# A change to a kernel

A Trainium2 kernel in Tile. Each change is traced through the code before it is run; then its result is given, and at the end why.

## The inputs

From the reference program:

~~~python
D_MODEL = 1024
BATCH = 1
SEQ = 512
DEPTH = 2
N_MIXERS = 3
N_SSD_LAYERS = (DEPTH + 2) // N_MIXERS
N_S5_LAYERS = (DEPTH + 1) // N_MIXERS
N_DSA_LAYERS = DEPTH // N_MIXERS
NORM_EPS = 1e-6
FFN_DIM = 2816
SSD_INNER = 2 * D_MODEL
SSD_HEAD_DIM = 64
SSD_HEADS = SSD_INNER // SSD_HEAD_DIM
SSD_GROUPS = 8
SSD_HEADS_PER_GROUP = SSD_HEADS // SSD_GROUPS
SSD_STATE = 128
SSD_CONV = 4
SSD_CONV_DIM = SSD_INNER + 2 * SSD_GROUPS * SSD_STATE
SSD_PROJ = SSD_INNER + SSD_CONV_DIM + SSD_HEADS
SCAN_CHUNK_MAX = 256
S5_GROUP_WIDTH = 16
S5_GROUPS = D_MODEL // S5_GROUP_WIDTH
S5_STATE = 64
ATTN_HEADS = 16
ATTN_HEAD_DIM = D_MODEL // ATTN_HEADS
IDX_HEADS = 8
IDX_DIM = 64
TOPK_MAX = 256
QUERY_BLOCK = 128
ROPE_THETA = 10000.0
DSA_Q = ATTN_HEADS * ATTN_HEAD_DIM
DSA_PROJ = DSA_SPLITS[-1] + IDX_HEADS
kernel_name = "hybrid_ssd_s5_dsa_macaron"
~~~

The reference program's inputs, by name, type and shape:

~~~text
x: float32 [1, 512, 1024]
ffn1_norm: float32 [2, 1024]
ffn1_w_in: float32 [2, 1024, 5632]
ffn1_w_out: float32 [2, 2816, 1024]
mix_norm: float32 [2, 1024]
ffn2_norm: float32 [2, 1024]
ffn2_w_in: float32 [2, 1024, 5632]
ffn2_w_out: float32 [2, 2816, 1024]
ssd_in_proj: float32 [1, 1024, 6176]
ssd_conv_w: float32 [1, 4, 4096]
ssd_conv_b: float32 [1, 4096]
ssd_dt_bias: float32 [1, 32]
ssd_a_log: float32 [1, 32]
ssd_d: float32 [1, 32]
ssd_gate_norm: float32 [1, 2048]
ssd_out_proj: float32 [1, 2048, 1024]
s5_b_re: float32 [1, 64, 64, 16]
s5_b_im: float32 [1, 64, 64, 16]
s5_c_re: float32 [1, 64, 16, 64]
s5_c_im: float32 [1, 64, 16, 64]
s5_lam_re: float32 [1, 64, 64]
s5_lam_im: float32 [1, 64, 64]
s5_log_step: float32 [1, 64]
s5_d: float32 [1, 1024]
s5_glu_w: float32 [1, 1024, 2048]
s5_glu_b: float32 [1, 2048]
dsa_in_proj: float32 [0, 1024, 1736]
dsa_out_proj: float32 [0, 1024, 1024]
final_norm: float32 [1024]
~~~

## The kernel

This version passes the check below. Parts that the changes do not touch are left out, as marked.

~~~python
import math
from contextlib import ExitStack
import concourse.bass as bass
import concourse.tile as tile
from concourse import mybir
from concourse.masks import make_identity
from concourse._compat import with_exitstack
F32 = mybir.dt.float32
F32R = mybir.dt.float32r
I32 = mybir.dt.int32
AF = mybir.ActivationFunctionType
OP = mybir.AluOpType
AX = mybir.AxisListType
T = 512
D = 1024
KD = 8
FF = 2816
FT = 22
# ... lines 19 to 22 left out
MAN = {mybir.EngineType.PE}
STAGES = ["f1_0", "ssd", "f2_0", "f1_1", "s5", "f2_1"]
@with_exitstack
def trunk_kernel(ctx, tc, x, ffn1_norm, ffn1_w_in, ffn1_w_out, mix_norm, ffn2_norm, ffn2_w_in, ffn2_w_out,
# ... lines 27 to 30 left out
    V, S, G, PE = nc.vector, nc.scalar, nc.gpsimd, nc.tensor
    const = ctx.enter_context(tc.tile_pool(name="const", bufs=1))
    wpool = ctx.enter_context(tc.tile_pool(name="wpool", bufs=3))
    hpool = ctx.enter_context(tc.tile_pool(name="hpool", bufs=8))
    work = ctx.enter_context(tc.tile_pool(name="work", bufs=2))
    psum = ctx.enter_context(tc.tile_pool(name="psum", bufs=4, space=bass.MemoryType.PSUM))
    dram = ctx.enter_context(tc.tile_pool(name="dram", bufs=1, space=bass.MemoryType.DRAM))
    def mm_ps():
        return psum.tile([128, 512], F32, tag="mm", name="mm", bufs=4)
    def aux_ps():
        return psum.tile([128, 512], F32, tag="aux", name="aux", bufs=4)
    def paced(dst, src):
        tc.keep_in_program_order(nc.sync.dma_start(dst, src))
    def rows_ap(src, r0, n, w=128):
        return bass.AP(tensor=src.tensor, offset=src.offset + r0 * w, ap=[[w, n], [1, w]])
# ... lines 46 to 56 left out
    xT = [const.tile([128, T], F32, name=f"xT{d}") for d in range(KD)]
    pre_es, xin_es = ExitStack(), ExitStack()
    pre = pre_es.enter_context(tc.tile_pool(name="pre0", bufs=2))
    xin = xin_es.enter_context(tc.tile_pool(name="xin", bufs=1))
    xt4 = xin.tile([128, 4, D], F32, name="xt4")
    def x_in(j, eng):
        js = slice(j * 256, j * 256 + 256)
        tc.keep_in_program_order(eng.dma_start(xt4[:, :, js], x[0].rearrange("(t p) d -> p t d", p=128)[:, :, js]))
    vrow = [xin.tile([n, 128], F32, name=f"vrow{i}") for i, n in enumerate((104, 128, 18, 16))]
    cols = [const.tile([128, v.shape[0]], F32, name=f"cols{i}") for i, v in enumerate(vrow)]
    C = {"f1": (3, 0), "cw": (1, 0), "sd": (2, 0), "dtb": (2, 16), "al": (2, 17)}
    def cols_of(i):
        n = vrow[i].shape[0]
        p = aux_ps()
        PE.transpose(p[:, :n], vrow[i], ident[0:n, 0:n])
# ... lines 72 to 76 left out
    for nm, src, n in (("mix", mix_norm, 16), ("f2", ffn2_norm, 16), ("fin", final_norm, 8),
                       ("gn", ssd_gate_norm, 16), ("cb", ssd_conv_b, 32), ("gb", s5_glu_b, 16)):
        G.dma_start(vrow[0][r:r + n], rows_ap(src, 0, n))
        C[nm] = (0, r)
        r += n
    G.dma_start(vrow[1], rows_ap(ssd_conv_w, 0, 128))
    sdr = xin.tile([16, 2], F32, name="sdr")
    G.dma_start(sdr, rows_ap(ssd_d, 0, 16, 2))
    for i, src in enumerate((ssd_dt_bias, ssd_a_log)):
        G.dma_start(vrow[2][16 + i:17 + i].rearrange("a (q h) -> a q h", q=4),
                    bass.AP(tensor=src.tensor, offset=src.offset, ap=[[32, 1], [0, 4], [1, 32]]))
# ... lines 88 to 91 left out
    def col(nm, j=0, n=1):
        i, r0 = C[nm]
        return cols[i][:, r0 + j:r0 + j + n]
    def both(*fs):
        return lambda: [f() for f in fs]
    def newton_rsqrt(ps4, n, scale):
        v = work.tile([128, 16], F32, name="nw_v")[:, :n]
        hv = work.tile([128, 16], F32, name="nw_h")[:, :n]
        y = work.tile([128, 16], F32, name="nw_y")[:, :n]
        a = work.tile([128, 16], F32, name="nw_a")[:, :n]
        V.tensor_scalar(v, ps4, scale, EPS, op0=OP.mult, op1=OP.add)
        V.tensor_scalar(hv, v, -0.5, None, op0=OP.mult)
        V.tensor_scalar(a.bitcast(I32), v.bitcast(I32), 1, None, op0=OP.logical_shift_right)
        V.tensor_scalar(y.bitcast(I32), a.bitcast(I32), -1, 0x5f3759df, op0=OP.mult, op1=OP.add)
        for _ in range(3):
# ... lines 107 to 110 left out
    def compact_sum(accs, p=None, first=True, last=True):
        p = p or aux_ps()
        for i, acc in enumerate(accs):
            for c in range(4):
                for q in range(4):
                    PE.matmul(p[q * 32:(q + 1) * 32, c:c + 1], acc[:, c * 128 + q * 32:c * 128 + q * 32 + 32],
                              ones[:, 0:1], start=first and i == 0 and c == 0, stop=last and i == len(accs) - 1,
                              skip_group_check=True)
        return p
    def bcast_rows(y4):
        p = aux_ps()
        for c in range(4):
            PE.transpose(p[:, c * 128:(c + 1) * 128], y4[:, c:c + 1].to_broadcast([128, 128]), ident)
        return p
    class Prep:
        def __init__(self, kind, gain, sink=None):
            self.kind, self.gain, self.sink = kind, gain, sink
            self.H, self.L = [None] * KD, [None] * KD
            self.acc = None
            self.later = []
        def square(self, d):
            sq = work.tile([128, T], F32, name="sq")
            S.activation(sq, xT[d], AF.Square)
            if d == 0:
                self.acc = work.tile([128, T], F32, name="acc", bufs=1)
                V.tensor_copy(self.acc, sq)
            elif d < KD - 1:
                V.tensor_tensor(self.acc, self.acc, sq, op=OP.add)
            else:
                self.sq = sq
        def take(self, d):
            g = col(self.gain[0], self.gain[1] + d)
            if self.kind == "hilo":
                h = hpool.tile([128, T], F32R, name="hH")
                S.activation(h, xT[d], AF.Copy, scale=g)
                lo = hpool.tile([128, T], F32R, name="hL")
                V.scalar_tensor_tensor(lo, xT[d], g, h.bitcast(F32), op0=OP.mult, op1=OP.subtract)
                self.H[d], self.L[d] = h, lo
                self.square(d)
            else:
                self.square(d)
                self.later.append(self.sink(d, g))
        def sums(self):
            self.ps = compact_sum([self.acc, self.sq])
        def flush(self):
            while self.later:
                self.later.pop(0)()
# ... lines 158 to 164 stand in the diff
        i = (eng or nc.sync).dma_start(st, src.rearrange("(k p) c -> p k c", p=128))
        return st, i
    def load_w(src, kt, eng=None):
        return split_w(fetch_w(src, kt, eng)[0], kt)
    def split_w(st, kt):
        hi = wpool.tile([128, KD, 128], F32R, name="whi", bufs=3)[:, :kt]
        S.copy(hi, st)
        lo = wpool.tile([128, KD, 128], F32R, name="wlo", bufs=3)[:, :kt]
        V.tensor_tensor(lo, st, hi.bitcast(F32), op=OP.subtract)
        return hi, lo
    def proj(ps, w, H, L, first=True, last=True):
        hi, lo = w
        n = len(H)
        for k in range(n):
            PE.matmul(ps, hi[:, k], H[k], start=first and k == 0, stop=False)
            PE.matmul(ps, hi[:, k], L[k], start=False, stop=False)
            PE.matmul(ps, lo[:, k], H[k], start=False, stop=last and k == n - 1)
    def ffn(pr, w_in, w_out, nxt, fill=(), ready=(), done=(), pad=0):
        fill, ready, done = list(fill), list(ready), list(done)
        def pop():
            if fill:
                fill.pop(0)()
        with tc.tile_pool(name="ffn", bufs=2) as fp:
            if pad:
                fp.tile([128, pad // 4], F32, name="pad", bufs=1)
            for a, b in PARTS:
                AH, AL = [], []
                for f in range(a, b):
                    if done:
                        pg, pu = done.pop(0)
                    else:
                        pg, pu = mm_ps(), mm_ps()
                        wg = ready.pop(0) if ready else load_w(w_in[:, f * 128:(f + 1) * 128], KD)
                        proj(pg, wg, pr.H, pr.L)
                        if f == 0:
                            pr.sums()
                        wu = ready.pop(0) if ready else load_w(w_in[:, FF + f * 128:FF + (f + 1) * 128], KD)
                        proj(pu, wu, pr.H, pr.L)
                        if f == 0:
                            pr.finish()
                    gt = fp.tile([128, T], F32, name="gt")
                    V.tensor_tensor(gt, pg, pr.rbc, op=OP.mult)
                    S.activation(gt, gt, AF.Silu)
                    up = fp.tile([128, T], F32, name="up")
                    V.tensor_tensor(up, pu, pr.rbc, op=OP.mult)
                    V.tensor_tensor(up, up, gt, op=OP.mult)
                    ah = fp.tile([128, T], F32R, name="ah", bufs=8)
                    S.copy(ah, up)
                    al = fp.tile([128, T], F32R, name="al", bufs=8)
                    V.tensor_tensor(al, up, ah.bitcast(F32), op=OP.subtract)
                    AH.append(ah)
                    AL.append(al)
                    pop()
                for d in range(KD):
                    po = mm_ps()
                    proj(po, load_w(w_out[a * 128:b * 128, d * 128:(d + 1) * 128], b - a), AH, AL)
                    V.scalar_tensor_tensor(xT[d], po, 0.5, xT[d], op0=OP.mult, op1=OP.add)
                    if b == FT:
                        nxt.flush()
                        nxt.take(d)
                    pop()
            while fill:
                fill.pop(0)()
        nxt.flush()
# ... lines 229 to 234 stand in the diff
            sc = es.enter_context(tc.tile_pool(name="ssdc", bufs=1))
            sp = es.enter_context(tc.tile_pool(name="ssd", bufs=2))
            sp.tile([128, 24], F32, name="pad", bufs=1)
            def dec2():
                m = sp.tile([128, 2, T], F32, name="dec")
                return m[:, 0], m[:, 1]
            wd = wpool.tile([128, KD, 128], F32, name="wst", bufs=4)
            nc.sync.dma_start(wd[:, :, 0:32], w_in[:, 6144:6176].rearrange("(k p) c -> p k c", p=128))
            for q in range(1, 4):
                G.tensor_copy(wd[:, :, q * 32:(q + 1) * 32], wd[:, :, 0:32])
            pd = mm_ps()
            proj(pd, split_w(wd, KD), pr.H, pr.L)
            pr.sums()
            pf = mm_ps()
            proj(pf, load_w(w_in[:, 4096:4224], KD), pr.H, pr.L)
            pr.finish()
            v = sp.tile([128, T], F32, name="y")
            V.tensor_tensor(v, pd, pr.rbc, op=OP.mult)
            V.tensor_scalar(v, v, col("dtb"), None, op0=OP.add)
            ax, ex = dec2()
            V.scalar_tensor_tensor(ax, v, -1.0, v, op0=OP.mult, op1=OP.max)
            S.activation(ex, ax, AF.Exp, scale=-1.0)
            w1 = sp.tile([128, T], F32, name="cv")
            V.tensor_scalar(w1, ex, 1.0, None, op0=OP.add)
            ln = sp.tile([128, T], F32, name="y")
            S.activation(ln, w1, AF.Ln)
            rw, dt = dec2()
            S.activation(rw, ln, AF.Exp, scale=-1.0)
            V.scalar_tensor_tensor(w1, w1, -1.0, ex, op0=OP.add, op1=OP.subtract)
            V.tensor_tensor(w1, w1, rw, op=OP.mult)
            V.scalar_tensor_tensor(dt, v, 0.0, ln, op0=OP.max, op1=OP.add)
            V.tensor_tensor(dt, dt, w1, op=OP.subtract)
            acol = sc.tile([128, 1], F32, name="acol")
            S.activation(acol, col("al"), AF.Exp)
            V.tensor_scalar(acol, acol, -1.0, None, op0=OP.mult)
# ... lines 270 to 291 left out
            def cs_rows(dst, h, parts):
                n = dst.shape[-1]
                G.dma_start(dst, bass.AP(tensor=d_cs.tensor, offset=d_cs.offset + h * T + T - n,
                                         ap=[[0, parts]] + [[T, k] for k in dst.shape[1:-1]] + [[1, n]]))
# ... lines 296 to 299 left out
            def dt_tok():
                ptk = aux_ps()
                for c in range(4):
                    PE.transpose(ptk[:, c * 128:(c + 1) * 128], pack[:, c * 128:(c + 1) * 128], ident)
                V.tensor_copy(tok.rearrange("p a b -> p (a b)"), ptk)
                pds = aux_ps()
                PE.matmul(pds[:, :128], ones[0:32], dd.rearrange("p a b -> p (a b)"), start=True, stop=True)
                V.tensor_copy(decS.rearrange("p a b -> p (a b)"), pds[:, :128])
            def conv(ct):
                c0 = 2048 + ct * 128
                p = pf
                if ct != 16:
                    p = mm_ps()
                    proj(p, load_w(w_in[:, c0:c0 + 128], KD), pr.H, pr.L)
                raws.append(raws.pop(0))
                raw = raws[0]
                V.tensor_tensor(raw[:, 4:], p, pr.rbc, op=OP.mult)
                cv = sp.tile([128, T], F32, name="cv")
                S.activation(cv, raw[:, 1:T + 1], AF.Copy, scale=col("cw", ct))
                for j in range(1, 4):
                    V.scalar_tensor_tensor(cv, raw[:, 1 + j:T + 1 + j], col("cw", j * 32 + ct), cv, op0=OP.mult,
                                           op1=OP.add)
                return cv
            def silu(cv, ct, nm):
                o = sp.tile([128, T], F32, name=nm)
                S.activation(o, cv, AF.Silu, bias=col("cb", ct))
                return o
            raws = [sc.tile([128, T + 4], F32, name=f"raw{i}") for i in range(2)]
            for raw in raws:
# ... lines 329 to 331 left out
            def pop():
                if pend:
                    pend.pop(0)()
            def out_rows(a, b, last=False):
                for d in range(KD):
                    po = mm_ps()
                    proj(po, load_w(w_out[a * 128:b * 128, d * 128:(d + 1) * 128], b - a), YH[a:b], YL[a:b])
                    V.tensor_tensor(xT[d], po, xT[d], op=OP.add)
                    if last:
                        nxt.take(d)
                    pop()
            def gate(ct, nm):
                p = mm_ps()
                proj(p, load_w(w_in[:, ct * 128:(ct + 1) * 128], KD), pr.H, pr.L)
                z = sp.tile([128, T], F32, name="cv")
                V.tensor_tensor(z, p, pr.rbc, op=OP.mult)
                sz = sp.tile([128, T], F32, name=nm)
                S.activation(sz, z, AF.Silu)
                return sz
            def scan(g, BT, CT, XS, SZ):
                st = {}
                def head():
                    pcb = aux_ps()
                    for c in range(4):
                        s = slice(c * 128, (c + 1) * 128)
                        PE.matmul(pcb[:, s], BT[:, s], CT[:, s], start=True, stop=True)
                    st["cb"] = sp.tile([128, T], F32, name="cb", bufs=1)
                    S.copy(st["cb"], pcb)
                    dtx = sp.tile([128, 4, 256], F32, name="dtx", bufs=1)
                    wx = sp.tile([128, 3, 256], F32, name="wx", bufs=1)
                    for c2 in range(2):
                        px = aux_ps()
                        for c in range(2):
                            for e in range(2):
                                PE.transpose(px[:, c * 256 + e * 128:c * 256 + e * 128 + 128],
                                             XS[e][:, (2 * c2 + c) * 128:(2 * c2 + c + 1) * 128], ident)
                        pv = px.rearrange("p (c h k) -> p c h k", c=2, h=4)
                        for dst, o in ((wx, 64), (dtx, 0)):
                            n = min(2, dst.shape[1] - 2 * c2)
                            V.tensor_tensor(dst[:, 2 * c2:2 * c2 + n].rearrange("p c (h k) -> p c h k", h=4), pv[:, :n],
                                            tok[:, 2 * c2:2 * c2 + n, o + 4 * g:o + 4 * g + 4][:, :, :, None]
                                            .to_broadcast([128, n, 4, 64]), op=OP.mult)
                    pbt = aux_ps()
                    for c in range(3):
                        s = slice(c * 128, (c + 1) * 128)
                        PE.transpose(pbt[:, s], BT[:, s], ident)
                    btok = sp.tile([128, 384], F32, name="btok", bufs=1)
                    S.copy(btok, pbt[:, :384])
                    st["dtx"], st["wx"], st["bt"] = dtx, wx, btok
                def states():
                    SS = [None] * 4
                    pst = [aux_ps() for _ in range(2)]
# ... lines 384 to 422 left out
                def outp(e):
# ... lines 424 to 431 left out
                    for c in range(4):
                        for hh in range(2):
                            s = slice(c * 128, (c + 1) * 128)
                            k0 = (2 * e + hh) * 64
# ... lines 436 to 457 left out
                def sums():
                    with tc.high_priority(4000):
                        norm()
# ... lines 461 to 464 left out
            fin = []
            for g in range(NG):
                BT = silu(conv(16 + g), 16 + g, "BT")
                pop()
                CT = silu(conv(24 + g), 24 + g, "CT")
                pop()
                XS, SZ = [], []
# ... lines 472 to 480 left out
                head, pend, last = scan(g, BT, CT, XS, SZ)
# ... lines 482 to 485 left out
                fin = [last]
# ... lines 487 to 493 left out
    s5 = {}
    def s5_setup(pp, part):
        if part == 0:
            s5["H"] = dram.tile([128, 64, 128], F32, name="d_H")
            s5["P"] = dram.tile([128, 64, 256], F32, name="d_P")
            s5["t"] = [dram.tile([128, 2, 8, 64], F32, name=f"d_t{i}") for i in range(8)]
            s5["dT"] = const.tile([16, 64], F32, name="p_dT")
        d_H, d_P, d_t = s5["H"], s5["P"], s5["t"]
        st = {}
        def sm(nm, n=64):
# ... lines 504 to 525 left out
            G.dma_start(st["step"], bass.AP(tensor=s5_log_step.tensor, offset=s5_log_step.offset,
                                               ap=[[0, 128], [1, 64]]))
# ... lines 528 to 579 left out
        def lam():
            lr, li, step = st["lr"], st["li"], st["step"]
            expf(step, step)
            yield
            a, th, n, s, sh, c = sm("a"), sm("th"), sm("n"), sm("s"), sm("sh"), sm("c")
# ... lines 585 to 650 left out
            for nm, e in (("ER", ER), ("EI", EI)):
                st[nm] = pp.tile([128, 64, 8], F32, name="p_r" + nm, bufs=1)
# ... lines 653 to 657 left out
            s5["rho"] = const.tile([128, 64], F32, name="rho")
# ... lines 659 to 753 left out
        def save(names):
            for nm in names:
                s5[nm] = dram.tile(list(st[nm].shape), F32, name="d_" + nm)
# ... lines 757 to 780 left out
    def s5_sink(d, g):
        hp = s5["up"].tile([128, 8, 64], F32, name="s5u")
        S.activation(hp.rearrange("p q k -> p k q"), xT[d].rearrange("p (k q) -> p k q", q=8), AF.Copy, scale=g)
        if "u" not in s5:
            s5["u"] = [dram.tile([128, 8, 64], F32, name=f"d_u{i}") for i in range(KD)]
# ... lines 786 to 790 left out
    def in_ops(i):
        if i not in s5_in:
            sp = s5["op"]
            U = sp.tile([128, 8, 64], F32, name="U", bufs=4)
            H = sp.tile([128, 8, 128], F32, name="opH", bufs=2)
            nc.sync.dma_start(H, s5["H"][:, gs8(i)])
            nc.sync.dma_start(U, s5["u"][i].rearrange("(g c) q k -> (c q) g k", c=16))
            tb = sp.tile([128, 2, 8, 64], F32, name="tb", bufs=3)
            nc.sync.dma_start(tb, s5["t"][i])
            s5_in[i] = U, H, tb
        return s5_in[i]
    def out_ops(i, h):
        if (i, h) not in s5_out:
            P_ = s5["op"].tile([128, 4, 256], F32, name="opP", bufs=5)
            nc.sync.dma_start(P_, s5["P"][:, i * 8 + h * 4:i * 8 + h * 4 + 4])
# ... lines 806 to 809 left out
    def glu_cols(j):
        c0 = (j % 2) * D + (j // 2) * 128
        return s5_glu_w[0, :, c0:c0 + 128]
    def res_w(j):
        st = wpool.tile([128, KD, 128], F32, name="wst", bufs=4)
        nc.sync.dma_start(st, glu_cols(j).rearrange("(k p) c -> p k c", p=128))
        hi = [hpool.tile([128, 4, 128], F32R, tag="hH", name="hH") for _ in range(2)]
        lo = [hpool.tile([128, 4, 128], F32R, tag="hL", name="hL") for _ in range(2)]
        for i in range(2):
            S.copy(hi[i], st[:, 4 * i:4 * i + 4])
            V.tensor_tensor(lo[i], st[:, 4 * i:4 * i + 4], hi[i].bitcast(F32), op=OP.subtract)
        res[j] = (hi, lo)
    def s5_stage(pr, nxt):
        with ExitStack() as es:
            sp = es.enter_context(tc.tile_pool(name="s5", bufs=2))
            rm = s5["op"].tile([128, 4, 16], F32, name="rm", bufs=1)
            V.tensor_tensor(rm, kmask[:, None, :].to_broadcast([128, 4, 16]),
                            pr.y4[:, :, None].to_broadcast([128, 4, 16]), op=OP.mult)
            p = aux_ps()
            PE.matmul(p[:, 0:64], qsel, rm.rearrange("p a b -> p (a b)"), start=True, stop=True)
            rL = s5["op"].tile([128, 64], F32, name="rL", bufs=1)
            V.tensor_copy(rL, p[:, 0:64])
            GH, GL = [None] * KD, [None] * KD
            def scan(i):
                U, W, tb = in_ops(i)
                V.tensor_tensor(U, U, rL[:, None, :].to_broadcast([128, 8, 64]), op=OP.mult)
                rh = sp.tile([128, 8, 64], F32, name="rh", bufs=1)
                G.memset(rh[:, :, 0:1], 0.0)
                G.tensor_copy(rh[:, :, 1:], s5["rho"][:, gs8(i)][:, :, None].to_broadcast([128, 8, 63]))
                pb = aux_ps()
                for g in range(8):
                    s = slice(g * 64, g * 64 + 64)
                    for hf in range(2):
                        m = slice(hf * 64, hf * 64 + 64)
                        PE.matmul(pb[m, s], W[:, g, m], U[:, g], start=True, stop=True)
                z1 = sp.tile([128, T], F32, name="z1", bufs=1)
                z2 = sp.tile([128, 8, 64], F32, name="z2")
                S.copy(fl(z2)[0:64], pb[64:128])
                S.copy(fl(z2)[64:128], pb[0:64])
# ... lines 849 to 855 left out
                G.memset(v1[:, :, 0:1], 0.0)
                S.copy(v2[0:64, :, 1:64], z[64:128, :, 0:63])
                S.copy(v2[64:128, :, 1:64], z[0:64, :, 0:63])
                V.tensor_tensor(v1[:, :, 1:64], z[:, :, 0:63], tb[:, 0, :, 0:63], op=OP.mult)
                V.tensor_tensor(v2[:, :, 1:64], v2[:, :, 1:64], tb[:, 1, :, 0:63], op=OP.mult)
                V.tensor_tensor(v1[:, :, 1:64], v1[:, :, 1:64], v2[:, :, 1:64], op=OP.subtract)
                return U, v1
            def mix(i, ins, gy):
                for h in range(2):
                    py = aux_ps()
                    for w, first in ((128, True), (0, False)):
                        for g in range(4):
                            for e in range(2):
                                PE.matmul(py[e * 64:e * 64 + 64, g * 128:g * 128 + 128], ins[e][0 if first else 1][:, h * 4 + g],
                                          out_ops(i + e, h)[:, g, w:w + 128], start=first and g == 0,
                                          stop=not first and g == 3, skip_group_check=True)
                    S.activation(gy[:, :, h * 4:h * 4 + 4].rearrange("p q g c -> p g q c"),
                                 py.rearrange("p (g q c) -> p g q c", g=4, q=8), AF.Gelu_apprx_tanh)
            def channels(i, gy):
# ... lines 875 to 877 left out
                for h in range(2):
                    pt = aux_ps()
                    for q in range(4):
                        PE.transpose(pt[:, q * 128:q * 128 + 128], gy[:, h * 4 + q].rearrange("p g c -> p (g c)"), ident)
                    pv = pt.rearrange("p (q e k) -> p q e k", q=4, e=2)
                    for e in range(2):
                        gh, gl = [t_[i + e][:, h * 256:h * 256 + 256].rearrange("p (q k) -> p q k", q=4) for t_ in (GH, GL)]
                        S.copy(gh, pv[:, :, e])
                        V.tensor_tensor(gl, pv[:, :, e], gh.bitcast(F32), op=OP.subtract)
            rps = [mm_ps() for _ in range(2 * NR)]
            def glu_k(i):
                for j in range(2 * NR):
                    hi, lo = res[j]
                    proj(rps[j], (hi[i // 4][:, i % 4:i % 4 + 1], lo[i // 4][:, i % 4:i % 4 + 1]), GH[i:i + 1],
                         GL[i:i + 1], first=i == 0, last=i == KD - 1)
            def glu_out(d, pv, pg):
                sg = sp.tile([128, T], F32, tag="z2", name="sg")
                S.activation(sg, pg, AF.Sigmoid, bias=col("gb", 8 + d))
                V.scalar_tensor_tensor(sg, pv, col("gb", d), sg, op0=OP.add, op1=OP.mult)
                xv = xT[d].rearrange("p (k q) -> p q k", q=8)
                V.tensor_tensor(xv, xv, sg.rearrange("p (q k) -> p q k", q=8), op=OP.add)
                nxt.take(d)
            ins = {}
            for i in range(0, KD + 2, 2):
                if i < KD:
# ... lines 903 to 905 left out
                    mix(i - 2, ins[i - 2], gy)
                if i >= 4:
                    glu_k(i - 4)
                    glu_k(i - 3)
                if i:
                    channels(i - 2, gy)
            p0, w0 = aux_ps(), load_w(glu_cols(2 * NR), KD, eng=G)
            n0 = KD - 2
            proj(p0, [w_[:, :n0] for w_ in w0], GH[:n0], GL[:n0], last=False)
            for i in (KD - 2, KD - 1):
                glu_k(i)
            proj(p0, [w_[:, n0:] for w_ in w0], GH[n0:], GL[n0:], first=False)
            for d in range(NR):
                glu_out(d, rps[2 * d], rps[2 * d + 1])
            for d in range(NR, KD):
                pp = []
                for j in (2 * d, 2 * d + 1):
                    if j == 2 * NR:
                        pp.append(p0)
                        continue
                    pp.append(aux_ps() if d in (2, 3) else mm_ps())
                    proj(pp[-1], load_w(glu_cols(j), KD, eng=G), GH, GL)
                glu_out(d, *pp)
    fin = {}
    def fin_sink(d, g):
        if "o" not in fin:
            fin["o"] = fin["p"].tile([128, 4, D], F32, name="fo", bufs=1)
        xg = fin["p"].tile([128, T], F32, name="xg")
        S.activation(xg, xT[d], AF.Copy, scale=g)
        def rows():
            p = aux_ps()
            for t in range(4):
                PE.transpose(p[:, t * 128:(t + 1) * 128], xg[:, t * 128:(t + 1) * 128], ident)
            V.tensor_copy(fin["o"][:, :, d * 128:(d + 1) * 128], p.rearrange("p (t c) -> p t c", t=4))
        return rows
# ... lines 941 to 947 stand in the diff
        if st == "s5":
            s5["op"] = op_es.enter_context(tc.tile_pool(name="s5op", bufs=2))
            s5["up"] = up_es.enter_context(tc.tile_pool(name="s5u", bufs=2))
            return Prep("s5", ("mix", 8), s5_sink)
        L = int(st[-1])
        return Prep("hilo", (st[:2], 8 * L))
    stages = list(STAGES)
    stages.append(None)
    prep = prep_for(stages[0])
    pre0 = s5_setup(pre, 0)
    wq = []
    def first_w(j, eng):
        c0 = (j % 2) * FF + (j // 2) * 128
        st_, ins = fetch_w(ffn1_w_in[0][:, c0:c0 + 128], KD, eng)
        tc.keep_in_program_order(ins)
        wq.append(st_)
    first_w(0, nc.sync)
    x_in(1, nc.sync)
    first_w(1, nc.sync)
    x_in(2, nc.sync)
    x_in(3, nc.sync)
    first_w(2, nc.sync)
    first_w(3, nc.sync)
    done = [(mm_ps(), mm_ps()) for _ in range(2)]
    with tc.manual_schedule(engines={mybir.EngineType.Activation, mybir.EngineType.DVE, mybir.EngineType.PE}):
        xps, w = {}, {}
        def turn(d):
            xps[d] = aux_ps()
            for t in range(4):
                PE.transpose(xps[d][:, t * 128:(t + 1) * 128], xt4[:, t, d * 128:(d + 1) * 128], ident)
        def split_x(d):
            p, g = xps[d], col(prep.gain[0], prep.gain[1] + d)
            prep.H[d] = hpool.tile([128, T], F32R, name="hH")
            S.activation(prep.H[d], p, AF.Copy, scale=g)
            prep.L[d] = hpool.tile([128, T], F32R, name="hL")
            V.scalar_tensor_tensor(prep.L[d], p, g, prep.H[d].bitcast(F32), op0=OP.mult, op1=OP.subtract)
        def part(i, j, k, n=1):
            proj(done[i][j], [w_[:, k:k + n] for w_ in w[2 * i + j]], prep.H[k:k + n], prep.L[k:k + n], first=k == 0,
                 last=k + n == KD)
        S.activation(warm, ones[:, 0:1], AF.Copy, scale=ones[:, 0:1])
        cols_of(3)
        def keep_x(d):
            if d % 2:
                S.copy(xT[d], xps[d])
            else:
                V.tensor_copy(xT[d], xps[d])
# ... lines 994 to 999 left out
        w[0] = split_w(wq[0], KD)
# ... lines 1001 to 1005 left out
        part(0, 0, 0, 2)
        w[1] = split_w(wq[1], KD)
        part(0, 0, 2, 2)
# ... lines 1009 to 1011 left out
        part(0, 1, 0, 4)
# ... lines 1013 to 1015 left out
        w[2] = split_w(wq[2], KD)
        part(0, 0, 4, 2)
        part(0, 1, 4, 2)
        part(0, 0, 6, 2)
        for d in range(KD - 1):
            prep.square(d)
        w[3] = split_w(wq[3], KD)
        part(0, 1, 6, 2)
        part(1, 0, 0, KD)
        prep.square(KD - 1)
        prep.sums()
        part(1, 1, 0, 4)
        prep.finish()
        part(1, 1, 4, 4)
        first_w(4, nc.sync)
        ready = [split_w(wq[4], KD)]
        late_cols()
    xin_es.close()
    ffns = [s for s in stages[:-1] if s[0] == "f"]
    s5_pre = []
    if "s5" in stages:
        before = [s for s in stages[:stages.index("s5")] if s[0] == "f"]
        s5_pre = before[-3:-1]
    for i, s in enumerate(stages[:-1]):
        pr, prep = prep, prep_for(stages[i + 1])
        nxt = prep
        if s == "ssd":
            with tc.manual_schedule(engines=MAN):
                ssd(pr, nxt)
        elif s == "s5":
            with tc.manual_schedule(engines=MAN):
                s5_stage(pr, nxt)
            op_es.close()
        else:
            L = int(s[-1])
            wi, wo = (ffn1_w_in, ffn1_w_out) if s[:2] == "f1" else (ffn2_w_in, ffn2_w_out)
            if s in s5_pre[:1]:
                ffn(pr, wi[L], wo[L], nxt, fill=pre0, ready=ready, done=done, pad=224)
                pre_es.close()
            elif s in s5_pre:
                with tc.tile_pool(name="pre1", bufs=2) as pp:
                    ffn(pr, wi[L], wo[L], nxt, fill=s5_setup(pp, 1))
            elif stages[i + 1] == "s5":
                fill = [lambda: None] * 46
                for j in range(2):
                    for h in range(2):
                        fill[24 + 4 * h + 2 * j] = lambda j=j, h=h: out_ops(j, h)
                for j in range(2):
                    fill[40 + 2 * j] = lambda j=j: in_ops(j)
                fill[44] = lambda: out_ops(2, 0)
                for j in range(2 * NR):
                    fill[39 + 2 * j] = lambda j=j: res_w(j)
# ... lines 1068 to 1074 stand in the diff
        else:
            S.activation(fin["o"][:, t], fin["o"][:, t], AF.Copy, scale=prep.y4[:, t:t + 1])
        (nc.sync, nc.scalar)[t % 2].dma_start(out[0, t * 128:(t + 1) * 128, :], fin["o"][:, t])
_INS = ["x", "ffn1_norm", "ffn1_w_in", "ffn1_w_out", "mix_norm", "ffn2_norm", "ffn2_w_in", "ffn2_w_out",
        "ssd_in_proj", "ssd_conv_w", "ssd_conv_b", "ssd_dt_bias", "ssd_a_log", "ssd_d", "ssd_gate_norm",
        "ssd_out_proj", "s5_b_re", "s5_b_im", "s5_c_re", "s5_c_im", "s5_lam_re", "s5_lam_im", "s5_log_step", "s5_d",
        "s5_glu_w", "s5_glu_b", "final_norm"]
_OUTS = [((1, 512, 1024), "float32")]
def kernel(**inputs):
    import numpy as _np
    import concourse.bacc as _bacc
    import concourse.tile as _tile
    from concourse import mybir as _mybir
    from concourse.bass_utils import run_bass_kernel_spmd as _run
    nc = _bacc.Bacc("TRN2", target_bir_lowering=False, num_devices=1)
    arrays, args = {}, []
    for name in _INS:
        a = _np.ascontiguousarray(inputs[name])
        arrays[f"in_{name}_dram"] = a
        args.append(nc.dram_tensor(f"in_{name}_dram", a.shape, _mybir.dt.from_np(a.dtype), kind="ExternalInput").ap())
    for i, (shape, dtype) in enumerate(_OUTS):
        dt = _mybir.dt.from_np(_np.dtype(dtype))
        args.append(nc.dram_tensor(f"out_{i}_dram", shape, dt, kind="ExternalOutput").ap())
    with _tile.TileContext(nc, schedule_with_timeline_sim=True) as tc:
        trunk_kernel(tc, *args)
    r = _run(nc, [arrays], core_ids=[0])
    return r.results[0]["out_0_dram"]
~~~

## The check

Each version is built for the chip and then run in the instruction-level simulator with its race detector on. The run must end, and the outputs must be finite and agree with the reference within bounds. A version can fail by a data race, a semaphore race, a deadlock, NaN or inf, wrong values, a read of memory that it has not written, or a refusal by the build. The simulator fills memory that was never written with NaN and refuses most reads of bytes that still belong to an earlier tile. Tile gives a tile its slot at its first write; tiles of one tag take their slots in the order in which the code first writes them, while other ready work may be reordered; a deadlock over slots is found when the kernel is built.

## Change 1, to the kernel above

~~~diff
--- before.py
+++ after.py
@@ -158,7 +158,7 @@
         def finish(self):
             self.y4 = newton_rsqrt(self.ps[:, 0:4], 4, 1.0 / D)
             if self.kind == "hilo":
-                self.rbc = work.tile([128, T], F32, name="rbc")
+                self.rbc = work.tile([128, T], F32, name="rbc", bufs=1)
                 S.copy(self.rbc, bcast_rows(self.y4))
     def fetch_w(src, kt, eng=None):
         st = wpool.tile([128, KD, 128], F32, name="wst", bufs=4)[:, :kt]
@@ -229,6 +229,289 @@
         if nxt.kind != "hilo":
             nxt.sums()
             nxt.finish()
+    def accumulate(dst, src):
+        G.dma_start(dst, src, accum_op=OP.add)
+    ALL = {mybir.EngineType.PE, mybir.EngineType.Activation, mybir.EngineType.DVE, mybir.EngineType.Pool,
+           mybir.EngineType.SP}
+    def ffn7(pr, w_in, w_out, nxt, parts, fill=(), late=None):
+        fill = list(fill)
+        c0, c1 = slice(0, 256), slice(256, 512)
+        items, at = [], {}
+        def add(key, src, kt):
+            at[key] = len(items)
+            items.append((src, kt))
+        for p, (a, b) in enumerate(parts):
+            for f in range(a, b):
+                add(("g", f), w_in[:, f * 128:(f + 1) * 128], KD)
+                if p == 0:
+                    add(("u", f), w_in[:, FF + f * 128:FF + (f + 1) * 128], KD)
+            for d in range(KD):
+                add((p, d), w_out[a * 128:b * 128, d * 128:(d + 1) * 128], b - a)
+        raws, whole = [], {}
+        def fetch_to(j):
+            while len(raws) < min(j + 1, len(items)):
+                raws.append(fetch_w(*items[len(raws)])[0])
+        def split(j):
+            if j < len(items) and j not in whole:
+                fetch_to(j)
+                whole[j] = split_w(raws[j], items[j][1])
+        sevens = list(range(parts[0][1], FT))
+        es = ExitStack()
+        fp = es.enter_context(tc.tile_pool(name="ffn7", bufs=max(b - a for a, b in parts)))
+        es7 = ExitStack()
+        sv = es7.enter_context(tc.tile_pool(name="seven", bufs=2, side="right"))
+        TH, TL = [None] * 4, [None] * 4
+        def pop():
+            if fill:
+                fill.pop(0)()
+        def build(k):
+            st = {}
+            g0, g1 = col(pr.gain[0], pr.gain[1] + k), col(pr.gain[0], pr.gain[1] + k + 4)
+            def parts_of_u():
+                n = st["n"] = sv.tile([128, 4, 256], F32, tag="ut", name="tn", bufs=4)
+                for i, c in ((1, c0), (0, c1)):
+                    V.scalar_tensor_tensor(n[:, i], xT[k][:, c], g0, pr.rbc[:, c], op0=OP.mult, op1=OP.mult)
+            def parts_of_v():
+                n = st["n"]
+                t = st["t"] = sv.tile([128, 4, 256], F32, tag="ut", name="tt", bufs=4)
+                V.scalar_tensor_tensor(n[:, 2:4].rearrange("p j c -> p (j c)"), xT[k + 4], g1, pr.rbc, op0=OP.mult,
+                                       op1=OP.mult)
+                V.tensor_tensor(t[:, 1], n[:, 1], n[:, 0], op=OP.subtract)
+            def sums():
+                n, t = st["n"], st["t"]
+                V.tensor_tensor(t[:, 3], n[:, 3], n[:, 0], op=OP.subtract)
+                V.scalar_tensor_tensor(t[:, 2], t[:, 1], -1.0, n[:, 3], op0=OP.mult, op1=OP.subtract)
+                V.scalar_tensor_tensor(t[:, 0], t[:, 2], -1.0, n[:, 2], op0=OP.mult, op1=OP.subtract)
+            def halves(j0, j1, src):
+                if TH[k] is None:
+                    TH[k] = sv.tile([128, 7, 256], F32R, name="th", bufs=4)
+                    TL[k] = sv.tile([128, 7, 256], F32R, name="tl", bufs=4)
+                S.copy(TH[k][:, j0:j1], src)
+                V.tensor_tensor(TL[k][:, j0:j1], src, TH[k][:, j0:j1].bitcast(F32), op=OP.subtract)
+            return [parts_of_u, parts_of_v, sums, lambda: halves(0, 4, st["t"]), lambda: halves(4, 7, st["n"][:, 1:4])]
+        def mul(ps, w, j, first=False):
+            hi, lo = w
+            for k in range(4):
+                mh, ml = TH[k][:, j], TL[k][:, j]
+                PE.matmul(ps[:, c0], hi[:, k], mh, start=first and k == 0, stop=False, skip_group_check=True)
+                PE.matmul(ps[:, c0], hi[:, k], ml, start=False, stop=False, skip_group_check=True)
+                PE.matmul(ps[:, c0], lo[:, k], mh, start=False, stop=k == 3, skip_group_check=True)
+        def gated(up, sign, gt, out):
+            AH, AL = out
+            V.scalar_tensor_tensor(up, up, sign, gt, op0=OP.mult, op1=OP.mult)
+            ah = fp.tile([128, T], F32R, name="ah")
+            S.copy(ah, up)
+            al = fp.tile([128, T], F32R, name="al")
+            V.tensor_tensor(al, up, ah.bitcast(F32), op=OP.subtract)
+            AH.append(ah)
+            AL.append(al)
+        pairs = {}
+        class Pair:
+            def __init__(self, f):
+                self.f, self.W = f, {}
+                j = FF + f * 128
+                self.u = sv.tile([128, KD, 128], F32, tag="ut", name="wu", bufs=4)
+                nc.sync.dma_start(self.u, w_in[:, j:j + 128].rearrange("(k p) c -> p k c", p=128))
+            def four(self, j, src, pool=None):
+                hi = hpool.tile([128, 4, 128], F32R, tag="hH", name="hH") if pool is None else \
+                    pool.tile([128, 4, 128], F32R, name="mh")
+                S.copy(hi, src)
+                lo = hpool.tile([128, 4, 128], F32R, tag="hL", name="hL") if pool is None else \
+                    pool.tile([128, 4, 128], F32R, name="ml")
+                V.tensor_tensor(lo, src, hi.bitcast(F32), op=OP.subtract)
+                self.W[j] = hi, lo
+            def five(self):
+                self.x5 = aux_ps().rearrange("p (k c) -> p k c", k=4)
+                V.tensor_tensor(self.x5, self.u[:, 0:4], self.u[:, 4:8], op=OP.add)
+            def add7(self):
+                fetch_to(at["g", self.f])
+                self.g = raws[at["g", self.f]]
+                accumulate(self.u[:, 0:4], self.g[:, 0:4])
+            def six(self):
+                V.tensor_tensor(self.u[:, 4:8], self.x5, self.g[:, 0:4], op=OP.add)
+            def add3(self):
+                accumulate(self.u[:, 4:8], self.g[:, 4:8])
+            def s5(self):
+                self.four(5, self.x5)
+            def s4(self):
+                self.four(4, self.u[:, 4:8], sv)
+            def s6(self):
+                self.four(6, self.u[:, 4:8])
+            def s7(self):
+                self.four(7, self.u[:, 0:4])
+            def s3(self):
+                self.four(3, self.u[:, 4:8])
+            def s12(self):
+                j = at["g", self.f]
+                split(j)
+                h, lo = whole[j]
+                self.W[1], self.W[2] = (h[:, 0:4], lo[:, 0:4]), (h[:, 4:8], lo[:, 4:8])
+            def acc_u4(self):
+                S.copy(self.up[:, c1], self.A[:, c0])
+            def c22(self):
+                V.tensor_tensor(self.up[:, c1], self.up[:, c1], self.E[:, c0], op=OP.add)
+            def silu0(self):
+                S.activation(self.gt[:, c0], self.gt[:, c0], AF.Silu)
+            def silu1(self):
+                S.activation(self.gt[:, c1], self.A[:, c0], AF.Silu)
+            def c21(self):
+                V.tensor_tensor(self.up[:, c0], self.up[:, c0], self.E[:, c0], op=OP.add)
+        def new_pair():
+            if len(pairs) < len(sevens):
+                f = sevens[len(pairs)]
+                pairs[f] = Pair(f)
+        def iteration(i, prev, more, out):
+            P = pairs[i]
+            N = pairs.get(i + 1) if more else None
+            P.gt, P.up = sv.tile([128, T], F32, name="gt"), sv.tile([128, T], F32, name="up")
+            j = at["g", i]
+            new_pair()
+            fetch_to(j + 3)
+            P.A, P.B = mm_ps(), mm_ps()
+            mul(P.A, P.W[1], 4, first=True)
+            if prev:
+                prev.acc_u4()
+            if N:
+                N.five()
+                N.add7()
+            if prev:
+                prev.c22()
+            split(j + 1)
+            if N:
+                N.s12()
+                N.s5()
+            S.copy(P.gt[:, c0], P.A[:, c0])
+            if prev:
+                mul(prev.A, prev.W[3], 6)
+            if N:
+                N.s4()
+                N.six()
+            if prev:
+                prev.silu0()
+                prev.silu1()
+            P.s3()
+            mul(P.B, P.W[2], 5, first=True)
+            V.tensor_tensor(P.gt[:, c0], P.gt[:, c0], P.B[:, c0], op=OP.add)
+            if prev:
+                mul(prev.E, prev.W[4], 0)
+                prev.c21()
+            mul(P.A, P.W[6], 2)
+            if N:
+                N.s6()
+                N.add3()
+            S.copy(P.up[:, c0], P.A[:, c0])
+            if prev:
+                gated(prev.up, -1.0, prev.gt, out)
+            P.E = aux_ps()
+            mul(P.E, P.W[7], 3, first=True)
+            if N:
+                N.s7()
+            else:
+                split(j + 2)
+            mul(P.A, P.W[5], 1)
+            pop()
+        fetch_to(2)
+        split(0)
+        split(1)
+        with tc.manual_schedule(engines=ALL):
+            todo = []
+            for p, (a, b) in enumerate(parts):
+                out = AH, AL = [], []
+                prev = None
+                for f in range(a, b):
+                    if p:
+                        iteration(f, prev, f + 1 < b, out)
+                        prev = pairs[f]
+                        continue
+                    pg, pu = mm_ps(), mm_ps()
+                    proj(pg, whole[2 * f], pr.H, pr.L)
+                    split(2 * f + 2)
+                    fetch_to(2 * f + 5)
+                    gt, up = sv.tile([128, T], F32, name="gt"), sv.tile([128, T], F32, name="up")
+                    if f == 0:
+                        pr.sums()
+                    else:
+                        for _ in range(2):
+                            todo and todo.pop(0)()
+                        V.tensor_tensor(gt, pg, pr.rbc, op=OP.mult)
+                        S.activation(gt, gt, AF.Silu)
+                    proj(pu, whole[2 * f + 1], pr.H, pr.L)
+                    split(2 * f + 3)
+                    fetch_to(2 * f + 6)
+                    if f == 0:
+                        pr.finish()
+                        V.tensor_tensor(gt, pg, pr.rbc, op=OP.mult)
+                        S.activation(gt, gt, AF.Silu)
+                        for k in range(4):
+                            todo += build(k)
+                    else:
+                        for _ in range(2):
+                            todo and todo.pop(0)()
+                    V.tensor_tensor(up, pu, pr.rbc, op=OP.mult)
+                    gated(up, 1.0, gt, out)
+                    pop()
+                n = b - a
+                last = b == FT
+                pos = []
+                steps = {}
+                if not last:
+                    def step(name):
+                        return lambda: getattr(pairs[b], name)()
+                    if p == 0:
+                        new_pair()
+                        new_pair()
+                    steps = {0: ["five"], 1: ["s5"], 2: ["s4"], 3: ["add7", "six"], 4: ["s6", "add3"], 6: ["s7"],
+                             7: ["s12"]}
+                def part(d, k0, k1):
+                    h, lo = whole[at[p, d]]
+                    proj(pos[d], (h[:, k0:k1], lo[:, k0:k1]), AH[k0:k1], AL[k0:k1], first=k0 == 0, last=k1 == n)
+                for d in range(KD):
+                    j = at[p, d]
+                    pos.append(mm_ps())
+                    outs = [d]
+                    if prev and d == 0:
+                        part(0, 0, n - 1)
+                        prev.acc_u4()
+                        prev.c22()
+                        mul(prev.A, prev.W[3], 6)
+                        prev.silu0()
+                        prev.silu1()
+                        mul(prev.E, prev.W[4], 0)
+                        prev.c21()
+                        gated(prev.up, -1.0, prev.gt, out)
+                        if last:
+                            es7.close()
+                            if late:
+                                late()
+                        outs = []
+                    elif prev and d == 1:
+                        part(1, 0, n - 1)
+                        part(0, n - 1, n)
+                        part(1, n - 1, n)
+                        outs = [0, 1]
+                    else:
+                        part(d, 0, n)
+                    if d < KD - 1 or last:
+                        split(j + 2)
+                    fetch_to(j + 5)
+                    for nm in steps.get(d, ()):
+                        getattr(pairs[b], nm)()
+                    todo and todo.pop(0)()
+                    for e in outs:
+                        V.scalar_tensor_tensor(xT[e], pos[e], 0.5, xT[e], op0=OP.mult, op1=OP.add)
+                        if last:
+                            nxt.flush()
+                            nxt.take(e)
+                        pop()
+                while not last and todo:
+                    todo.pop(0)()
+            while fill:
+                fill.pop(0)()
+            nxt.flush()
+            if nxt.kind != "hilo":
+                nxt.sums()
+                nxt.finish()
+        es.close()
     def ssd(pr, nxt):
         w_in, w_out = ssd_in_proj[0], ssd_out_proj[0]
         with ExitStack() as es:
@@ -941,7 +1224,6 @@
     op_es, up_es = ExitStack(), ExitStack()
     def prep_for(st):
         if st is None:
-            fin["p"] = ctx.enter_context(tc.tile_pool(name="fin", bufs=2))
             return Prep("final", ("fin", 0), fin_sink)
         if st == "ssd":
             return Prep("hilo", ("mix", 0))
@@ -1068,7 +1350,10 @@
                 ffn(pr, wi[L], wo[L], nxt, fill=fill)
                 up_es.close()
             else:
-                ffn(pr, wi[L], wo[L], nxt)
+                def late():
+                    fin["p"] = ctx.enter_context(tc.tile_pool(name="fin", bufs=2, side="right"))
+                with tc.manual_schedule(engines=MAN):
+                    ffn7(pr, wi[L], wo[L], nxt, ((0, 5), (5, 10), (10, 14), (14, 18), (18, 22)), late=late)
     for t in range(4):
         if t % 2:
             V.tensor_scalar(fin["o"][:, t], fin["o"][:, t], prep.y4[:, t:t + 1], None, op0=OP.mult)
~~~

### Trace

1. Hunks in order.
 - `finish`: `rbc` goes from 2 buffers to `bufs=1` (work pool).
 - New `accumulate` (Pool-queue DMA with `accum_op`), `ALL`, and `ffn7`. Its tags are ah/al (pool `ffn7`, bufs 5), and ut (4), th/tl (4), mh/ml, gt, up (2 each) in right-side pool `seven`. It reuses wst (4), whi/wlo (3), hH/hL (8), mm (4), aux (4).
 - `prep_for(None)` no longer opens pool `fin`.
 - The final `else` branch, reached only by f2_1, calls `ffn7` with parts (0,5),(5,10),(10,14),(14,18),(18,22). `late` opens `fin` on the right.

2. rbc in one slot. Could a later stage overwrite it while it is still read? Each `finish` that writes `rbc` after the first one runs inside its own stage, after the earlier stage's last reader in code order, and the new write waits for the old tile's release. Inside f2_1 the `build` closures read `pr.rbc`, and the only later `finish` is the final Prep, whose kind is not "hilo". Safe.

3. Algebra. With X scaled by gain and rbc: n1=B11, n0=B12, n2=B21, n3=B22. t1=B11−B12=−T1, t3=B22−B12=T3, t2=−t1−n3=−T2, t0=−t2−n2=T4. TH[0..6] is T4, −T1, −T2, T3, B11, B21, B22. The weights are five=A21+A22, seven=A21+A11, six=five+A11, three=six+A12, which is the Winograd form with the up rows negated.
 - A = P1, then +six·(−T2) = P1+P6 = U2, then +five·(−T1) = U4, then +three·B22 = C12, the gate in c1.
 - gt c0 = P1+P2 = C11.
 - up c1 = U4+P7 = C22; up c0 = U2+P7+four·T4 = C21. Both carry the minus sign that `gated(prev.up, -1.0, ...)` removes.
 The values are right.

4. Order of the partial reads. `acc_u4` and `c22` precede `mul(prev.A, prev.W[3], 6)` and `mul(prev.E, prev.W[4], 0)`. `S.copy(P.gt...)` comes before P.A receives W6, and `S.copy(P.up...)` before W5. All are data dependencies on tiles, so semaphores follow. A and E each own a bank; only the first `mul` has `start`, so later ones add where bits are set. The Trainium skill's PSUM page allows a synchronised read in mid-group, and says last_mm has no effect, so an early `stop` does not end the sum; `skip_group_check=True` is passed.

5. xT against `build`. Does the residual update of part 0 damage inputs of pending closures? 20 closures exist; f=1..4 pop 4 each, so 16 are done, the last being parts_of_u(3). At d=0 `todo.pop(0)` runs parts_of_v(3), which reads xT[7], before xT[0] is updated. The remaining three read only n and t.

6. Tag ut. The first writes run tn0, tt0, tn1, tt1, tn2, tt2, tn3, then wu(5), wu(6) from the two `new_pair()` calls, then tt3. When tt3 is written, tn3, wu5 and wu6 are live: four in four. wu(7) in iteration(5) follows the halves popped at d=2 and d=3. In steady state live u tiles are i, i+1 and the new i+2, since u(i−1) ends at its `s3`. Four slots suffice.

7. mh/ml, two slots. In iteration i, `N.s4()` writes mh(i+1) while mh(i) is live and mh(i−1) is still to be read by `mul(prev.E, prev.W[4], 0)`, later in the code. Three tiles in two slots: does this deadlock? Activation stops at that copy until the PE has done prev.E. The PE must first do A·W1, prev.A·W3 and B·W2. W1 and W2 were split during the previous iteration or d loop, W3 was made in iteration i−1, and c22 is earlier on DVE. Bank B(i−2) is already released. Nothing the PE needs lies behind the blocked copy, nor behind ml's subtract on DVE. So it is a stall, not a cycle; ordering binds each engine, not the whole program.

8. hH/hL. pr.H ends at f=4, before `s5` at d=1 of part 0. At `N.s7` live tiles are 3,5,6,7 of pair i and 5,6,7 of i+1: seven of eight.

9. wst, whi, mm, aux.
 - Part 0, d=7: `fetch_to(22)` leaves 19..22 live, and 18 was split at d=6. Four of four. Iteration 7 fetches 23 into 19's slot; 19's `add3` ran in iteration 5.
 - whi at d=0 with prev: items j, j+1, j+2, three; `split(j+2)` at d=1 follows the last part of items 0 and 1.
 - mm: A(i−1), A(i), B(i), with B(i−1) finished; pos[0] and pos[1] fit beside A and B of the last pair.
 - aux: prev.E, x5, E, at most three.
 - gt/up: prev and P, two. ah/al: at most five per part; the next part's first `ah` comes after all the out projections.

10. Accumulating DMA. The Trainium skill's DMA page ties accumulate to GpSimd and warns that another DMA's write to the same bytes meanwhile is lost. u[0:4]: loaded, read by `five`, accumulated, read by `s7`. u[4:8]: loaded, read by `five`, read by `s4`, written by `six`, read by `s6`, accumulated, read by `s3`. Each access overlaps the DMA's destination or source tile, so Tile orders it by completion. The two accumulates name disjoint halves, each element once, F32 on both sides.

11. Operand legality. `five` writes fp32 to PSUM from two SBUF inputs of equal start partition; `six`, `c22` and `c21` have one PSUM input each; Pool never touches PSUM. hH as [4,128] F32R is 2048 bytes, equal to [512].

12. Space, bytes per partition: seven 16384+28672+28672+8192+8192=90112; ffn7 20480; wpool 40960; hpool 32768; xT 16384; work 4096+2048+2048+512=8704. Sum 209408. Known const: cols 1088, rho 256, p_dT 256, giving 211008; ident and ones at about 512 each give about 212032. Against about 208 KiB, under 1 KiB remains for qsel, kmask and other constants. Several allocations are in omitted lines, so the total cannot be closed; nothing printed exceeds the limit, and `bufs=1` on rbc saves 2048.

13. Pool `fin`. First use is `take(0)` at d==1 of the last part; `late()` ran at d==0, after `gated` and `es7.close()`. Its 20 KiB fits where `seven` was. It stays open while left-side `ffn7` closes; the sides differ. The nested manual_schedule is builder behaviour not shown.

14. Weighing. No certain fault was found. The tightest new accesses are the mh rotation, closed by the PE having no dependence behind `N.s4()`, and the accumulates into `u`, closed by tile dependencies. The main remaining risk is the build refusing for space, less so a slot cycle. The forecast is a pass.

Verdict before the run: it passes the check (chance of passing: 77 in 100).

### Result

The version passed the check.

## Why change 1 passed

A near version deadlocked:

~~~text
DeadlockException: Deadlock detected!
Tile wst_14560 (needed by I-14561, InstDMACopy from kernel.py::165) is waiting for a slot of tag 'wst' (without tag= or offset=, a tile's tag is its name) of pool 'wpool' (bufs=4); all of that tag's slots are held by wst_14424, wst_14465, wst_14502, wst_14530.
Tile tt_14506 (needed by I-14508, InstTensorTensor from kernel.py::279) is waiting for a slot of tag 'ut' of pool 'seven' (bufs=3); all of that tag's slots are held by tn_14469, wu_14478, wu_14480.
If the tiles on a line above must be live at the same time, raise bufs= for their tag or give some of them another tag.
[cut]
~~~

From that version to this one:

~~~diff
--- before.py
+++ after.py
@@ -269,10 +269,10 @@
             g0, g1 = col(pr.gain[0], pr.gain[1] + k), col(pr.gain[0], pr.gain[1] + k + 4)
             def parts_of_u():
-                n = st["n"] = sv.tile([128, 4, 256], F32, tag="ut", name="tn", bufs=3)
+                n = st["n"] = sv.tile([128, 4, 256], F32, tag="ut", name="tn", bufs=4)
                 for i, c in ((1, c0), (0, c1)):
                     V.scalar_tensor_tensor(n[:, i], xT[k][:, c], g0, pr.rbc[:, c], op0=OP.mult, op1=OP.mult)
             def parts_of_v():
                 n = st["n"]
-                t = st["t"] = sv.tile([128, 4, 256], F32, tag="ut", name="tt", bufs=3)
+                t = st["t"] = sv.tile([128, 4, 256], F32, tag="ut", name="tt", bufs=4)
                 V.scalar_tensor_tensor(n[:, 2:4].rearrange("p j c -> p (j c)"), xT[k + 4], g1, pr.rbc, op0=OP.mult,
                                        op1=OP.mult)
@@ -311,5 +311,5 @@
                 self.f, self.W = f, {}
                 j = FF + f * 128
-                self.u = sv.tile([128, KD, 128], F32, tag="ut", name="wu", bufs=3)
+                self.u = sv.tile([128, KD, 128], F32, tag="ut", name="wu", bufs=4)
                 nc.sync.dma_start(self.u, w_in[:, j:j + 128].rearrange("(k p) c -> p k c", p=128))
             def four(self, j, src, pool=None):
@@ -1354,5 +1354,5 @@
                     fin["p"] = ctx.enter_context(tc.tile_pool(name="fin", bufs=2, side="right"))
                 with tc.manual_schedule(engines=MAN):
-                    ffn7(pr, wi[L], wo[L], nxt, ((0, 5), (5, 11), (11, 17), (17, 22)), late=late)
+                    ffn7(pr, wi[L], wo[L], nxt, ((0, 5), (5, 10), (10, 14), (14, 18), (18, 22)), late=late)
     for t in range(4):
         if t % 2:
~~~

The tightest place is tag `ut` at the change from part 0 to part 1. After f=4, 16 of the 20 `build` closures have run, the last being `parts_of_u` for k=3, so tn3 is live. The two `new_pair()` calls then give slots to two `wu` tiles, and at d=0 `todo.pop(0)` runs `parts_of_v`, whose `V.tensor_tensor(t[:, 1], ...)` first writes tt3. That makes four live tiles, and `bufs=4` holds them.

With `bufs=3` the message shows this point: `tt_14506`, needed by an InstTensorTensor, waits while `tn_14469`, `wu_14478` and `wu_14480` hold the tag. tn3 is freed only after `halves(4, 7, ...)`, which comes after the tt write. The `wu` tiles are freed only after later DVE and Activation work (`s7`, then `s3`). Under `tc.manual_schedule(engines=ALL)` DVE cannot pass the blocked write. The waiting `wst_14560` is likely a consequence, since splits need the stalled engines.

The rule comes from the message and from code order. A `ut` slot is 4096 bytes per partition. Shortening the longest part from 6 to 5 saves 2 × 2048 = 4096 in `ah` and `al`, so the printed total stays equal. The two edits apart were not run.

On a chip. No chip run of this version is shown, and a pass in the simulator leaves that open.

The trace in hindsight. The forecast was right, and step 6 decided it: it lists tn3, wu5, wu6 and tt3, "four in four", the tiles the near version's message names.

One count is false. Step 8: "seven of eight". At `N.s7` the multiplications with `P.W[6]` and `P.W[7]` are already issued, so the hH tiles with readers still to come are 3 and 5 of pair i and 5, 6, 7 of pair i+1: five. The conclusion stands.

Step 12's sums recount to 209408 and 211008. It rested on left-out allocations and guessed about 512 bytes each for ident and ones; the result settles that everything fits. It also settles the doubts over the nested manual_schedule (step 13) and the mh rotation (step 7).

To carry over. List all their first writes in code order, across the phase boundary too, when tiles of several names share one tag under a manual schedule of straight code (no `If` or loop block inside), and count those whose last use does not come before the next first write; the highest such count plus the tile being written (three and one here) is a `bufs` that is enough. Fewer can still pass, as the `mh` tiles do with two, when the reader that frees a slot waits on nothing behind the blocked write.
